# A change to a kernel

A Trainium2 kernel in Tile. Each change is traced through the code before it is run; then its result is given, and at the end why.

## The inputs

From the reference program:

~~~python
D_MODEL = 1024
BATCH = 1
SEQ = 1024
DEPTH = 1
D_MIX = 2 * D_MODEL
D_POOL = D_MIX // 2
D_MLSTM = D_MIX - D_POOL
POOL_WINDOWS = (2, 4, 8, 16)
N_POOL_GROUPS = len(POOL_WINDOWS)
POOL_GROUP_DIM = D_POOL // N_POOL_GROUPS
N_HEADS = 4
HEAD_DIM = D_MLSTM // N_HEADS
QKV_BLOCK = 4
N_QKV_BLOCKS = D_MLSTM // QKV_BLOCK
CONV_WIDTH = 5
CHUNK = 128
N_DIRS = 2
EPS = 1e-6
NEG_INF = -1e30
D_MIX_2 = D_MODEL
HEAD_DIM_2 = 64
W_A = D_MIX_2 // 4
W_B = D_MIX_2 // 4
W_C = D_MIX_2 - W_A - W_B
N_HEADS_A = W_A // HEAD_DIM_2
N_Q_HEADS = W_C // HEAD_DIM_2
GQA_GROUP = 4
N_KV_HEADS = N_Q_HEADS // GQA_GROUP
KV_W = N_KV_HEADS * HEAD_DIM_2
CONV_WIDTH_2 = 31
CONV_PAD = CONV_WIDTH_2 // 2
WINDOW = 128
BLOCK = 128
N_BUCKETS = 32
MAX_DISTANCE = 128
LN_EPS = 1e-5
NEG_INF_2 = -1e30
DEEPNORM_ALPHA = (2 * DEPTH) ** 0.25
DEEPNORM_BETA = (8 * DEPTH) ** -0.25
SPLITS = (W_A, W_A, W_A,
          W_B, W_B, W_B,
          W_C, KV_W, KV_W, W_C)
_drawn_inputs = setup_inputs
def setup_inputs(seed=0):
    out = dict(first_inputs(seed))
    for name, value in second_inputs(seed + 1).items():
        if name != "x":
            out[name + "_2"] = value
    return out
def setup_inputs(seed=0):
    import zlib
    import numpy as np
    out = dict(_drawn_inputs(seed))
    spreads = {}
    factors = {'conv_b': 3.953,
     'ln_in_b_2': 2.77,
     'gmlp_ln_g_2': 8.0,
     'gmlp_ln_b_2': 53.043,
     'b_spatial_2': 6.273,
     'conv_b_2': 8.0,
     'conv_ln_g_2': 8.0,
     'conv_ln_b_2': 39.963,
     'attn_sink_2': 64.0,
     'rel_bias_2': 5.475,
     'post_ln_b_2': 2.737}
    for name, (base, spread) in spreads.items():
        noise = np.random.default_rng([zlib.crc32(name.encode()), seed]).standard_normal(out[name].shape)
        drawn = base * np.exp(spread * noise) if base else spread * noise
        out[name] = __import__('jax').numpy.asarray(drawn.astype(out[name].dtype))
    for name, factor in factors.items():
        out[name] = (out[name] * factor).astype(out[name].dtype)
    return out
~~~

## The kernel

This version passes the check below. Parts that the changes do not touch are left out, as marked.

~~~python
import math
from contextlib import ExitStack
import numpy as np
import concourse.bass as bass
import concourse.tile as tile
from concourse import mybir
F32 = mybir.dt.float32
F32R = mybir.dt.float32r
BF16 = mybir.dt.bfloat16
AF = mybir.ActivationFunctionType
ALU = mybir.AluOpType
DRAM = bass.MemoryType.DRAM
PSUM = bass.MemoryType.PSUM
P = 128
S = 1024
NJ = S // P
D = 1024
KD = D // P
NH = 4
HD = 256
WINDOWS = (2, 4, 8, 16)
NB = 64 // 2
EPS = 1e-6
LN_EPS = 1e-5
BIG = 1e30
ALPHA = 2.0 ** 0.25
GELU_C = math.sqrt(2.0 / math.pi)
V_GIN, V_PSC, V_CB, V_MHW, V_SKIP, V_CW = 0, 8, 16, 24, 32, 40
V_CW2, V_CB2, V_CLG, V_CLB, V_EDGE = 80, 142, 144, 146, 148
NV = 208
class Net:
    def __init__(self, tc, a, out, dbg=None):
        self.tc, self.nc, self.a, self.out, self.dbg = tc, tc.nc, a, out, dbg or {}
        self.uid = 0
        self.pb = {"b": 4, "pj": 4}
    def name(self, s):
        self.uid += 1
        return f"{s}_{self.uid}"
    def pool(self, stack, name, side="left", bufs=1):
        return stack.enter_context(
            self.tc.tile_pool(name=name, bufs=bufs, side=side, reuse_waits="tile")
        )
    def t(self, pool, shape, tag, dt=F32, bufs=None):
        return pool.tile(shape, dt, tag=tag, name=self.name(tag), bufs=bufs)
    def bank(self, tag="b"):
        return self.ps.tile([P, 512], F32, tag=tag, name=self.name(tag), bufs=self.pb[tag])
    def load(self, dst, src):
        self.nc.sync.dma_start(dst, src)
    def split(self, src, hi, lo, lo_eng):
        self.nc.scalar.activation(hi, src, AF.Copy)
        lo_eng.tensor_tensor(lo, src, hi.bitcast(F32), ALU.subtract)
    def mm(self, *args, **kw):
        self.nc.tensor.matmul(*args, **kw)
    def tr(self, out, in_, n=P):
        self.nc.tensor.transpose(out, in_, self.ident[:n, :n])
    def slot(self, dt=F32):
        return self.t(self.ws, [P, KD, P], "w", dt)
    def weight(self, src, lo_eng=None):
        raw = self.slot()
        self.load(raw[:], src)
        hi = self.slot(F32R)
        lo = self.slot(F32R)
        self.split(raw[:], hi[:], lo[:], lo_eng or self.nc.gpsimd)
        return hi, lo
    def half_t(self, b, wts, xhi, xlo, h):
        whi, wlo = wts
        sl = slice(h * 512, (h + 1) * 512)
        n = 0
        for w, x in ((whi, xhi), (whi, xlo), (wlo, xhi)):
            for k in range(KD):
                self.mm(b[:], w[:, k, :], x[:, k, sl], start=n == 0, stop=n == 3 * KD - 1)
                n += 1
    def proj_t(self, src, xhi, xlo, lo_eng=None):
        wts = self.weight(src, lo_eng)
        banks = [self.bank("pj"), self.bank("pj")]
        for h in range(2):
            self.half_t(banks[h], wts, xhi, xlo, h)
        return banks
    def proj_t2(self, srcs, xhi, xlo):
        wts = [self.weight(x) for x in srcs]
        banks = [[self.bank("pj"), self.bank("pj")] for _ in srcs]
        for h in range(2):
            for b, w in zip(banks, wts):
                self.half_t(b[h], w, xhi, xlo, h)
        return banks
    def rsqrt(self, out, in_, n):
        self.nc.gpsimd.tensor_tensor(
            out, in_, self.mhalf[:, 0:1].to_broadcast([P, n]), ALU.pow
        )
    def setup(self, stack):
        nc, a = self.nc, self.a
        c = self.pool(stack, "const")
        self.ps = stack.enter_context(self.tc.tile_pool(name="ps", bufs=3, space=PSUM))
        self.dram = stack.enter_context(
            self.tc.tile_pool(name="dram", bufs=1, space=DRAM)
        )
        self.cst = self.t(c, [P, 3 * P], "cst")
        self.ident = self.cst[:, 0:P]
        self.mask = [self.cst[:, P : 2 * P], self.cst[:, 2 * P : 3 * P]]
        self.vec = self.t(c, [P, NV], "vec")
        self.mhalf = self.t(c, [P, 1], "mhalf")
        self.hvec = self.t(c, [P, V_EDGE], "hvec")
        d = self.dram
        self.d_h = d.tile([S, D], F32, name="d_h")
        self.d_x2 = d.tile([S, D], F32, name="d_x2")
        self.d_q = d.tile([KD, P, S], F32, name="d_q")
        self.d_qq = d.tile([4, P, S], F32, name="d_qq")
        self.d_v = d.tile([NJ, P, D], F32, name="d_v")
        self.d_c = d.tile([NJ, P, D], F32, name="d_c")
        self.d_wz = d.tile([KD, P, S], F32, name="d_wz")
        self.d_sk = d.tile([KD, P, S], F32, name="d_sk")
        self.d_m = d.tile([2, NJ, NH, P], F32, name="d_m")
        self.d_w = d.tile([2, NJ, NH, P], F32, name="d_w")
        self.d_dc = d.tile([2, NH, NJ], F32, name="d_dc")
        self.d_bias = d.tile([8, P, 512], F32, name="d_bias")
    def consts(self):
        nc, a = self.nc, self.a
        nc.vector.memset(self.mhalf[:], -0.5)
        self.load(self.cst[:], a["consts"])
        self.load(self.vec[:], a["vec"])
        nc.vector.tensor_scalar(self.hvec[:], self.vec[:, 0:V_EDGE], 0.5, None, ALU.mult)
# ... lines 122 to 169 left out
    def zgate(self, banks, out):
        nc = self.nc
        for h in range(2):
            sl = slice(h * 512, h * 512 + 512)
            nc.scalar.activation(out[:, sl], banks[h][:], AF.Tanh, scale=0.5)
            nc.vector.scalar_tensor_tensor(
                out[:, sl], out[:, sl], 1.0, banks[h][:], ALU.add, ALU.mult
            )
    def pool_branch(self, uhi, ulo, yhi, ylo):
        nc, a = self.nc, self.a
        PADL = 8
# ... lines 181 to 232 left out
            def zproj(g):
                zz = []
                for i in range(2):
                    banks = self.proj_t(a["w_in"][8 + 2 * g + i], uhi, ulo)
                    z = self.t(p, [P, S], "z", bufs=3)
                    self.zgate(banks, z)
                    zz.append(z)
                return zz
# ... lines 241 to 300 left out
    def mx_branch(self, uhi, ulo, cT, sts, gacc):
        nc, a = self.nc, self.a
        with ExitStack() as st:
# ... lines 304 to 307 left out
            def fold(i):
# ... lines 309 to 315 left out
                A = self.t(p, [P, P], "A", bufs=2)
# ... lines 317 to 344 left out
            def post(i, um, A, rc, rv):
                c = cT[:, i, :]
                for which, src, r, dst in ((0, um[:, 2 : S + 2], rv, self.d_v), (1, c, rc, self.d_c)):
                    stg = self.t(p, [P, NJ, P], "stg", bufs=4)
                    for j0 in range(0, NJ, 3):
# ... lines 350 to 355 left out
                        if which == 0:
                            nc.scalar.activation(stg[:, j0 : j0 + nj, :], b3[:, :, 0:P], AF.Copy)
                        else:
                            nc.vector.tensor_copy(stg[:, j0 : j0 + nj, :], b3[:, :, 0:P])
                        ga = gacc[:, j0 : j0 + nj, :]
                        if i == 0 and which == 0:
                            nc.vector.tensor_copy(ga, b3[:, :, P:144])
                        else:
                            nc.vector.tensor_tensor(ga, ga, b3[:, :, P:144], ALU.add)
                    self.load(dst[:, :, i * P : (i + 1) * P].rearrange("j p c -> p j c"), stg[:])
# ... lines 366 to 418 left out
    def gates(self, gacc, gsm):
        nc, a = self.nc, self.a
        R = 36
        DR = (slice(0, 4), slice(32, 36))
        with ExitStack() as st:
# ... lines 424 to 426 left out
            def rows(tag):
                return self.t(p, [R, NJ, P], tag)
# ... lines 429 to 455 left out
            def flat(x, d):
                v = x[DR[d]].rearrange("r j t -> r (j t)")
                return v if d == 0 else v[:, ::-1]
            for d in range(2):
                nc.vector.tensor_tensor_scan(flat(b, d), flat(mk, d), flat(rf, d), 0.0, ALU.mult, ALU.add)
# ... lines 461 to 470 left out
            for d in range(2):
                rev = slice(None, None, 1 if d == 0 else -1)
                nc.vector.tensor_tensor_scan(
                    mn[DR[d], rev], cm[DR[d], rev, ends[d]], b[DR[d], rev, ends[d]], 0.0, ALU.max, ALU.add
# ... lines 475 to 530 left out
    def ln_head_t(self, p, hs, sts, free, j):
        nc = self.nc
        tk = slice(j * P, (j + 1) * P)
        def fetch(src):
            if len(free) < 2:
                t = self.t(p, [P, KD, P], "rw", bufs=2)
                parts = [t[:, 0:4, :], t[:, 4:8, :]]
            else:
                parts = [sts[:, free.pop(0), :, :] for _ in range(2)]
            for q, x in enumerate(parts):
                self.load(x, src[4 * q : 4 * q + 4, :, tk].rearrange("k p t -> p k t"))
            return [x.rearrange("p k t -> p (k t)") for x in parts]
# ... lines 543 to 551 left out
    def mlstm(self, hs, sts, om):
        nc = self.nc
        with ExitStack() as st:
# ... lines 555 to 559 left out
            C = {}
# ... lines 561 to 563 left out
            def prep(step, d):
                j = step if d == 0 else NJ - 1 - step
                tk = slice(j * P, (j + 1) * P)
                rc = d * 4
# ... lines 568 to 607 left out
            def core(step, d, vt, pt, cn, qt):
                j = step if d == 0 else NJ - 1 - step
                rc = d * 4
                for h in range(NH):
# ... lines 612 to 623 left out
                    if step < NJ // 2:
                        nc.scalar.activation(hsl, b[:, 0:HD], AF.Copy, scale=den[:])
                    else:
                        nc.vector.scalar_tensor_tensor(hsl, b[:, 0:HD], den[:], hsl, ALU.mult, ALU.add)
                    if step == NJ - 1:
                        continue
                    x = (d * NH + h) * NJ + j
                    for k in range(2):
# ... lines 632 to 634 left out
                        if step == 0:
                            nc.scalar.activation(C[d, h][:, k, :], sb[:, 0 : HD + 2], AF.Copy)
                        else:
                            nc.vector.scalar_tensor_tensor(
                                C[d, h][:, k, :],
# ... lines 640 to 671 left out
    def ln_stats(self, p, x):
        nc = self.nc
        st6 = self.t(p, [P, 2, 6], "ls6", bufs=2)
        mv = self.t(p, [P, 2], "lmv", bufs=2)
        for q in range(2):
            nc.vector.bn_stats(st6[:, q, :], x[:, q * 512 : (q + 1) * 512])
        nc.vector.bn_aggr(mv[:], st6[:].rearrange("p a b -> p (a b)"))
        return mv
    def ln_apply(self, x, mu, rs, g, b):
        nc = self.nc
        nc.vector.scalar_tensor_tensor(x, x, mu, g, ALU.subtract, ALU.mult)
        nc.vector.scalar_tensor_tensor(x, x, rs, b, ALU.mult, ALU.add)
    def bcast_row(self, pool, r, tag):
        t = self.t(pool, [P, D], tag)
        self.load(t[:], self.a["rows"][r : r + 1, :].to_broadcast([P, D]))
        return t
    def background(self, gen):
        self.bg = gen
    def tick(self, n=None):
        while self.bg is not None and (n is None or n > 0):
            try:
                next(self.bg)
            except StopIteration:
                self.bg = None
            if n is not None:
                n -= 1
# ... lines 698 to 700 left out
        def conv():
            for i in range(2):
                cw = V_CW2 + 31 * i
                nc.vector.tensor_scalar(
                    acc[:, i, :], yps[i][:, 0:S], self.hvec[:, cw : cw + 1], self.vec[:, V_CB2 + i : V_CB2 + i + 1], ALU.mult, ALU.add
                )
                yield
                for k in range(1, 31):
                    nc.vector.scalar_tensor_tensor(
                        acc[:, i, :], yps[i][:, k : k + S], self.hvec[:, cw + k : cw + k + 1], acc[:, i, :], ALU.mult, ALU.add
                    )
                    yield
# ... lines 713 to 766 left out
    def gelu2(self, p, out, z):
        nc = self.nc
        n = z.shape[-1]
        t1 = self.t(p, [P, 512], "g1", bufs=3)[:, 0:n]
        nc.scalar.activation(t1, z, AF.Square)
        nc.vector.tensor_scalar(t1, t1, 0.044715, 1.0, ALU.mult, ALU.add)
        nc.vector.tensor_tensor(t1, t1, z, ALU.mult)
        nc.scalar.activation(t1, t1, AF.Tanh, scale=GELU_C)
        nc.vector.scalar_tensor_tensor(out, t1, 1.0, z, ALU.add, ALU.mult)
# ... lines 776 to 850 left out
    def kv_proj(self, xhi, xlo, kh, kl, vn):
        nc, a = self.nc, self.a
        banks = self.proj_t(a["w_in_2"][4], xhi, xlo)
        for flip in range(2):
            for h in range(2):
                sl = slice(h * 512, h * 512 + 512)
                for kv in range(2):
                    r = slice(kv * 64, kv * 64 + 64)
                    o = slice(64 - kv * 64, 128 - kv * 64) if flip else r
                    nc.scalar.activation(kh[o, kv, sl], banks[h][r, :], AF.Copy)
            for h in range(2):
                sl = slice(h * 512, h * 512 + 512)
                for kv in range(2):
                    r = slice(kv * 64, kv * 64 + 64)
                    o = slice(64 - kv * 64, 128 - kv * 64) if flip else r
                    nc.vector.tensor_tensor(kl[o, kv, sl], banks[h][r, :], kh[o if flip else r, kv, sl].bitcast(F32), ALU.subtract)
        self.tick(6)
        vT = self.slot()
# ... lines 869 to 874 left out
    def v_back(self, vT, vn):
        nc = self.nc
        for q in range(2):
            b = self.bank()
            for n in range(4):
                self.tr(b[:, n * P : (n + 1) * P], vT[:, 4 * q + n, :])
            b4 = b[:].rearrange("p (n g e) -> p n g e", n=4, g=2)
            hi, lo = vn[:, 4 * q : 4 * q + 4, :, 0:64], vn[:, 4 * q : 4 * q + 4, :, 64:128]
            nc.scalar.activation(hi, b4, AF.Copy)
            nc.vector.tensor_tensor(lo, b4, hi.bitcast(F32), ALU.subtract)
    def q_proj(self, i, xhi, xlo):
        nc, a = self.nc, self.a
        banks = self.proj_t(a["w_in_2"][i], xhi, xlo)
        qT = self.slot()
        for h in range(2):
            nc.scalar.activation(
                qT[:, 4 * h : 4 * h + 4, :],
                banks[h][:].rearrange("p (k t) -> p k t", t=P),
                AF.Copy,
                scale=0.125,
            )
        self.load(self.d_qq[i], qT[:].rearrange("p k t -> p (k t)"))
    def att_prep(self, p, n):
        nc = self.nc
        tq = slice(n * P, (n + 1) * P)
        ql = self.slot()[:, 0:4, :]
        self.load(ql, self.d_qq[:, :, tq].rearrange("i p t -> p i t"))
        qe = self.t(p, [P, 4, P], "qe", F32R, bufs=2)
        qo = self.t(p, [P, 4, P], "qo", F32R, bufs=2)
        lo, up = slice(0, 64), slice(64, 128)
        nc.scalar.activation(qe[lo], ql[lo], AF.Copy)
        nc.scalar.activation(qo[up], ql[up], AF.Copy)
        nc.vector.tensor_tensor(qe[up], ql[lo], qe[lo].bitcast(F32), ALU.subtract)
        nc.vector.tensor_tensor(qo[lo], ql[up], qo[up].bitcast(F32), ALU.subtract)
        small = [self.t(p, [P, 8], t, bufs=3) for t in ("mx", "sm", "nm", "es", "rd")]
        k0 = max(n - 1, 0) * P
        k1 = min(n + 2, NJ) * P
        return n, qe, qo, k0, k1 - k0, k0 - (n - 1) * P, small
    def att_scores(self, p, st, g, bias, sink, kh, kl):
        nc = self.nc
        n, qe, qo, k0, nk, bo, (mx, sm, nm, es, rd) = st
        gs = slice(4 * g, 4 * g + 4)
        sc = []
        for h in range(4 * g, 4 * g + 4):
            b = self.bank()
            q, hr = (qe, slice(0, 64)) if h % 2 == 0 else (qo, slice(64, 128))
            self.mm(b[:, 0:nk], q[:, h // 2, :], kh[:, g, k0 : k0 + nk], start=True, stop=False)
            self.mm(b[:, 0:nk], q[hr, h // 2, :], kl[hr, g, k0 : k0 + nk], start=False, stop=True)
            s = self.t(p, [P, 384], "s", bufs=8)
            nc.vector.tensor_tensor_reduce(
                out=s[:, 0:nk],
                in0=b[:, 0:nk],
                in1=bias[:, h, bo : bo + nk],
                scale=1.0,
                scalar=-BIG,
                op0=ALU.add,
                op1=ALU.max,
                accum_out=mx[:, h : h + 1],
            )
            sc.append(s)
        nc.vector.tensor_tensor(mx[:, gs], mx[:, gs], sink[:, gs], ALU.max)
        nc.vector.tensor_scalar(nm[:, gs], mx[:, gs], -1.0, None, ALU.mult)
        nc.vector.tensor_tensor(es[:, gs], sink[:, gs], mx[:, gs], ALU.subtract)
        nc.scalar.activation(es[:, gs], es[:, gs], AF.Exp)
        for i, s in enumerate(sc):
            h = 4 * g + i
            nc.scalar.activation(
                s[:, 0:nk], s[:, 0:nk], AF.Exp, bias=nm[:, h : h + 1], accum_out=sm[:, h : h + 1]
            )
        return sc
    def att_norm(self, st, g, sc):
        nc = self.nc
        n, qe, qo, k0, nk, bo, (mx, sm, nm, es, rd) = st
        gs = slice(4 * g, 4 * g + 4)
        nc.vector.tensor_tensor(rd[:, gs], sm[:, gs], es[:, gs], ALU.add)
        nc.vector.reciprocal(rd[:, gs], rd[:, gs])
        for i, s in enumerate(sc):
            h = 4 * g + i
            nc.gpsimd.tensor_scalar(s[:, 0:nk], s[:, 0:nk], rd[:, h : h + 1], 0.5, ALU.mult, ALU.mult)
    def att_tr(self, p, st, g, sc):
        nc = self.nc
        nk = st[4]
        nb = nk // P
        ph = self.t(p, [P, 3, 4, P], "ph", F32R)
        pl = self.t(p, [P, 3, 4, P], "pl", F32R)
        for i, s in enumerate(sc):
            b = self.bank()
            for q in range(nb):
                self.tr(b[:, q * P : (q + 1) * P], s[:, q * P : (q + 1) * P])
            b3 = b[:, 0:nk].rearrange("p (q t) -> p q t", t=P)
            o = (i % 2) * 2 + i // 2
            nc.scalar.activation(ph[:, 0:nb, o, :], b3, AF.Copy)
            nc.vector.tensor_tensor(pl[:, 0:nb, o, :], b3, ph[:, 0:nb, o, :].bitcast(F32), ALU.subtract)
        return ph, pl
    def att_pv(self, st, g, sc, ph, pl, vn, y2):
        nc = self.nc
        n, qe, qo, k0, nk, bo, small = st
        nb = nk // P
        ob = self.bank("pj")
        m = 0
        for x in (ph, pl):
            for q in range(nb):
                self.mm(ob[:], vn[:, k0 // P + q, g, :], x[:, q, :, :], start=m == 0, stop=m == 2 * nb - 1)
                m += 1
        t = sc[-1]
        lo, up = slice(0, 64), slice(64, 128)
        for o, i, c in ((lo, up, 0), (up, lo, 256)):
            nc.scalar.activation(t[o, 0:256], ob[i, c : c + 256], AF.Copy)
            nc.vector.tensor_tensor(t[o, 0:256], ob[o, c : c + 256], t[o, 0:256], ALU.add)
        y = y2[:, 4 + 2 * g : 6 + 2 * g, n * P : (n + 1) * P]
        nc.gpsimd.tensor_tensor(y, y, t[:, 0:256].rearrange("p (a t) -> p a t", t=P), ALU.mult)
    def att_start(self, p, kh, kl):
        a = self.a
        bias = self.t(p, [P, 8, 384], "bias")
        d = self.d_bias[:]
        self.load(
            bias[:], bass.AP(tensor=d.tensor, offset=d.offset + 127, ap=[[511, P], [P * 512, 8], [1, 384]])
        )
        sink = self.t(p, [P, 8], "sink")
        self.load(sink[:], a["sink"][None, :].to_broadcast([P, 8]))
        return bias, sink, kh, kl
    def att_out(self, p1, common, vn, y2, xhi, xlo, xst):
        nc, a = self.nc, self.a
        with ExitStack() as st:
            p = self.pool(st, "att")
            def scores(b, g):
                return self.att_scores(p, b, g, *common)
            gates = {}
            ws = {}
            def tiles(pool, c, kh):
                ws[c, kh] = [self.t(pool, [P, 4, 512], f"f{x}{c}{kh}", F32R) for x in ("hi", "lo")]
            def convert(c, kh, q, eng):
                raw = self.slot()[:].rearrange("p (m k) c -> p m k c", m=2)
                m = 4 * c + 2 * q
                self.load(raw, a["w_out_2"][m : m + 2, :, 4 * kh : 4 * kh + 4, :].rearrange("m p k c -> p m k c"))
                hi, lo = (x[:, :, q * 256 : q * 256 + 256].rearrange("p k (m c) -> p m k c", c=P) for x in ws[c, kh])
                self.split(raw, hi, lo, eng)
            def gate(i, h):
                if h == 0:
                    gates[i] = self.weight(a["w_in_2"][6 + i]), [self.bank("pj"), self.bank("pj")]
                w, banks = gates[i]
                self.half_t(banks[h], w, xhi, xlo, h)
                if h:
                    self.zgate(banks, y2[:, 4 + i, :])
            blk = [self.att_prep(p1, 0)]
            live = {}
            def unit(u):
                if u < 2 * NJ:
                    n, g = divmod(u, 2)
                    live[u] = blk[n], g, scores(blk[n], g)
                    if g == 0 and n + 1 < NJ:
                        blk.append(self.att_prep(p1, n + 1))
            def stage(u, first=None, second=None):
                if u - 1 in live:
                    pt = self.att_tr(p, *live[u - 1])
                if u in live:
                    self.att_norm(*live[u])
                if first:
                    first()
                if u - 1 in live:
                    self.att_pv(*live.pop(u - 1), *pt, vn, y2)
                unit(u + 1)
                if second:
                    second()
            unit(0)
            gate(0, 0)
            gate(0, 1)
            stage(0, lambda: gate(1, 0), lambda: gate(1, 1))
            stage(1, lambda: gate(2, 0), lambda: gate(2, 1))
            tiles(self.pool(st, "w2a"), 0, 0)
            for q in range(2):
                convert(0, 0, q, nc.gpsimd)
            stage(2, lambda: (gate(3, 0), gate(3, 1)))
            xst.close()
            r = self.pool(st, "w2", side="right")
            for c, kh in ((0, 1), (1, 0), (1, 1)):
                tiles(r, c, kh)
            for q in range(2):
                convert(0, 1, q, nc.vector)
            pg, pb = self.bcast_row(r, 3, "row3"), self.bcast_row(r, 4, "row4")
            def start(j):
                yh, yl = self.slot(F32R), self.slot(F32R)
                self.split(y2[:, :, j * P : (j + 1) * P], yh[:], yl[:], nc.gpsimd)
                x = self.t(r, [P, D], "x2l", bufs=2)
                self.load(x[:], self.d_x2[j * P : (j + 1) * P, :])
                return yh, yl, x
            def part(c, kh, yh, yl, x):
                if kh == 0:
                    gates[c] = self.bank("pj")
                b = gates[c]
                hi, lo = ws[c, kh]
                n = 12 * kh
                for yy, w in ((yh, hi), (yh, lo), (yl, hi)):
                    for k in range(4):
                        self.mm(b[:], yy[:, 4 * kh + k, :], w[:, k, :], start=n == 0, stop=n == 3 * KD - 1)
                        n += 1
                if kh:
                    sl = slice(c * 512, c * 512 + 512)
                    nc.vector.scalar_tensor_tensor(x[:, sl], x[:, sl], ALPHA, b[:], ALU.mult, ALU.add)
            def finish(j, x):
                mv = self.ln_stats(r, x)
                ve = self.t(r, [P, 1], "lve", bufs=2)
                rs = self.t(r, [P, 1], "lrs", bufs=2)
                nc.vector.tensor_scalar(ve[:], mv[:, 1:2], LN_EPS, None, ALU.add)
                self.rsqrt(rs[:], ve[:], 1)
                for c in range(2):
                    sl = slice(c * 512, c * 512 + 512)
                    self.ln_apply(x[:, sl], mv[:, 0:1], rs[:], pg[:, sl], pb[:, sl])
                    self.load(self.out[j * P : (j + 1) * P, sl], x[:, sl])
            lag = 5
            for u in range(3, 2 * NJ + lag):
                j, c = divmod(u - lag, 2)
                if j < 0:
                    stage(u)
                    for q in range(2):
                        convert(1, u - 3, q, nc.gpsimd)
                    continue
                if c == 0:
                    y = start(j)
                stage(u, lambda: part(c, 0, *y), lambda: part(c, 1, *y))
                if c:
                    finish(j, y[2])
    def build(self):
        with ExitStack() as top:
            self.setup(top)
            self.ws = self.pool(top, "ws", bufs=6)
            hp = self.pool(top, "hp", side="right")
            ust = ExitStack()
            up = self.pool(ust, "up")
            uhi = self.t(up, [P, KD, S], "uhi", F32R)
            ulo = self.t(up, [P, KD, S], "ulo", F32R)
            self.front(uhi, ulo)
            self.bias_rows()
            with ExitStack() as st:
                yp = self.pool(st, "yp", side="right")
                yhi = self.t(hp, [P, KD, S], "big", F32R)
                ylo = self.t(yp, [P, KD, S], "ylo", F32R)
                self.pool_branch(uhi, ulo, yhi, ylo)
                self.out_pool(yhi, ylo)
            sst = ExitStack()
            gsm = self.pool(sst, "gsm", side="right")
            sts = self.t(gsm, [P, NJ, NH, P], "sts")
            cT = self.t(hp, [P, KD, S], "big")
            gap = self.pool(ust, "gap")
            gacc = self.t(gap, [P, NJ, 16], "gacc")
            self.mx_branch(uhi, ulo, cT, sts, gacc)
            self.mz_branch(uhi, ulo, cT, gacc, gsm)
            ust.close()
            hs = self.t(hp, [P, NJ, D], "big")
            with ExitStack() as st:
                om = OutM(self, st, hs)
                self.mlstm(hs, sts, om)
                sst.close()
                xst = ExitStack()
                xp = self.pool(xst, "xp", side="right")
                x2hi = self.t(xp, [P, KD, S], "x2hi", F32R)
                x2lo = self.t(xp, [P, KD, S], "x2lo", F32R)
                om.rest(x2hi, x2lo)
            y2 = self.t(hp, [P, KD, S], "big")
            with ExitStack() as keep:
                kp = self.pool(keep, "attk")
                kh = self.t(kp, [P, 2, S], "kh", F32R)
                kl = self.t(kp, [P, 2, S], "kl", F32R)
                vn = self.t(kp, [P, NJ, 2, P], "vn", F32R)
                cst = ExitStack()
                cf = self.pool(cst, "confa", side="right")
                acc = self.t(cf, [P, 2, S], "acc")
                self.conf_front(cf, x2hi, x2lo, acc)
                self.spatial(x2hi, x2lo, y2)
                p1 = self.pool(keep, "att1")
                common = self.att_start(p1, kh, kl)
                vT = self.kv_proj(x2hi, x2lo, kh, kl, vn)
                back = self.conf_back(acc)
                for i in range(4):
                    self.q_proj(i, x2hi, x2lo)
                    if i == 0:
                        self.v_back(vT, vn)
                        self.tick()
                    else:
                        next(back, None)
                for i in range(2):
                    self.zgate(self.proj_t(self.a["w_in_2"][14 + i], x2hi, x2lo), y2[:, 2 + i, :])
                    self.nc.vector.scalar_tensor_tensor(
                        y2[:, 2 + i, :], acc[:, i, :], 0.5, y2[:, 2 + i, :], ALU.mult, ALU.mult
                    )
                cst.close()
                self.att_out(p1, common, vn, y2, x2hi, x2lo, xst)
class OutM:
    def __init__(self, net, st, hs):
        self.n, self.hs, self.st = net, hs, st
        self.hp = net.pool(st, "wmh")
        self.pw = net.pool(st, "wmw")
        self.w = {}
        self.ys = {}
        self.open = {}
    def tiles(self, pool, c, kh):
        n = self.n
        self.w[c, kh] = [n.t(pool, [P, 4, 512], f"m{x}{c}{kh}", F32R) for x in ("hi", "lo")]
    def fetch(self, raws, c, kh, q):
        n = self.n
        raw = n.t(raws, [P, KD, P], "rw", bufs=2)[:].rearrange("p (m k) c -> p m k c", m=2)
        n.load(raw, n.a["w_out"][1, 4 * c + 2 * q : 4 * c + 2 * q + 2, :, 4 * kh : 4 * kh + 4, :].rearrange("m p k c -> p m k c"))
        return raw
    def convert(self, raw, c, kh, q, eng):
        hi, lo = (
            x[:, :, q * 256 : q * 256 + 256].rearrange("p k (m c) -> p m k c", c=P) for x in self.w[c, kh]
        )
        self.n.split(raw, hi, lo, eng)
    def start(self, j):
        n = self.n
        yh, yl = n.slot(F32R), n.slot(F32R)
        n.split(self.hs[:, j, :].rearrange("p (k t) -> p k t", t=P), yh[:], yl[:], n.nc.gpsimd)
        self.ys[j] = [yh, yl, None]
    def fetch_h(self, j):
        n = self.n
        h = n.t(self.hp, [P, D], "h", bufs=2)
        n.load(h[:], n.d_h[j * P : (j + 1) * P, :])
        self.ys[j][2] = h
    def part(self, j, c, kh):
        n = self.n
        yh, yl, _ = self.ys[j]
        if kh == 0:
            self.open[j, c] = n.bank("pj")
        b = self.open[j, c]
        hi, lo = self.w[c, kh]
        i = 12 * kh
        for yy, w in ((yh, hi), (yh, lo), (yl, hi)):
            for k in range(4):
                n.mm(b[:], yy[:, 4 * kh + k, :], w[:, k, :], start=i == 0, stop=i == 23)
                i += 1
    def add(self, j, c):
        h = self.ys[j][2]
        sl = slice(c * 512, c * 512 + 512)
        self.n.nc.vector.tensor_tensor(h[:, sl], h[:, sl], self.open.pop((j, c))[:], ALU.add)
    def half(self, j, c):
        self.part(j, c, 0)
        self.part(j, c, 1)
        self.add(j, c)
    def finish(self, j):
        n, nc = self.n, self.n.nc
        h = self.ys[j][2]
        p = self.hp
        go, g2, b2 = self.rows
        ss = n.t(p, [P, 2], "ss", bufs=2)
        for c in range(2):
            sl = slice(c * 512, c * 512 + 512)
            nc.scalar.activation(n.bank()[:], h[:, sl], AF.Square, accum_out=ss[:, c : c + 1])
        nc.vector.tensor_tensor(h[:], h[:], go[:], ALU.mult)
        mv = n.ln_stats(p, h)
        v = n.t(p, [P, 3], "v", bufs=2)
        nc.vector.tensor_tensor(v[:, 0:1], ss[:, 0:1], ss[:, 1:2], ALU.add)
        nc.vector.tensor_scalar(v[:, 0:1], v[:, 0:1], 1.0 / D, EPS, ALU.mult, ALU.add)
        nc.vector.reciprocal(v[:, 1:2], v[:, 0:1])
        nc.vector.tensor_scalar(v[:, 1:2], mv[:, 1:2], v[:, 1:2], LN_EPS, ALU.mult, ALU.add)
        n.rsqrt(v[:, 0:2], v[:, 0:2], 2)
        nc.vector.tensor_tensor(v[:, 2:3], v[:, 0:1], v[:, 1:2], ALU.mult)
        n.ln_apply(h[:], mv[:, 0:1], v[:, 2:3], g2[:], b2[:])
        n.load(n.d_x2[j * P : (j + 1) * P, :], h[:])
    def xpose(self, j):
        n, nc = self.n, self.n.nc
        h = self.ys[j][2]
        tk = slice(j * P, (j + 1) * P)
        for q in range(2):
            b = n.bank()
            for k in range(4):
                n.tr(b[:, k * P : (k + 1) * P], h[:, (4 * q + k) * P : (4 * q + k + 1) * P])
            b3 = b[:].rearrange("p (k t) -> p k t", t=P)
            hi = self.xhi[:, 4 * q : 4 * q + 4, tk]
            nc.scalar.activation(hi, b3, AF.Copy)
            nc.vector.tensor_tensor(self.xlo[:, 4 * q : 4 * q + 4, tk], b3, hi.bitcast(F32), ALU.subtract)
    def early(self, raws):
        n = self.n
        for c, kh in ((0, 0), (0, 1), (1, 0)):
            self.tiles(self.pw, c, kh)
            for q in range(2):
                self.convert(self.fetch(raws, c, kh, q), c, kh, q, n.nc.gpsimd if q else n.nc.vector)
                yield
        for j in (4, 3):
            self.start(j)
            self.fetch_h(j)
            self.half(j, 0)
            yield
        self.start(5)
        self.last = [self.fetch(raws, 1, 1, q) for q in range(2)]
    def bridge(self):
        n = self.n
        p = n.pool(self.st, "wmc")
        self.tiles(p, 1, 1)
        for q in range(2):
            self.convert(self.last[q], 1, 1, q, n.nc.vector)
        self.part(4, 1, 0)
        self.part(3, 1, 0)
        yield
        self.part(5, 0, 0)
        self.part(5, 0, 1)
        self.part(5, 1, 0)
        yield
        self.rows = [n.bcast_row(p, r, f"row{r}") for r in range(3)]
    def rest(self, xhi, xlo):
        self.xhi, self.xlo = xhi, xlo
        order = (4, 3, 5, 2, 1, 0, 6, 7)
        for i, j in enumerate(order):
            if i >= 2:
                self.fetch_h(j)
            if i >= 3:
                self.half(j, 0)
                self.half(j, 1)
            else:
                self.part(j, 1, 1)
                if i == 2:
                    self.add(j, 0)
                self.add(j, 1)
            if i + 3 < NJ:
                self.start(order[i + 3])
            self.finish(j)
            if i:
                self.xpose(order[i - 1])
        self.xpose(order[-1])
def _layout(i):
    f = np.float32
    def arr(n):
        return np.asarray(i[n])
    def mt(w):
        k, m = w.shape
        return w.reshape(k // P, P, m // P, P).transpose(2, 1, 0, 3)
# ... lines 1300 to 1309 left out
    def blk(w, tr):
        if tr:
            w = w.transpose(0, 2, 1)
        r = np.zeros((KD, P, P), f)
        w = w.reshape(KD, 32, 4, 4)
        for n in range(32):
            r[:, 4 * n : 4 * n + 4, 4 * n : 4 * n + 4] = w[:, n]
        return r
# ... lines 1318 to 1321 left out
    def ch(a):
        return np.asarray(a).reshape(-1, P).T
# ... lines 1324 to 1332 left out
    out["vec"] = np.concatenate(
        [
            ch(arr("norm_in_g")[0]), ch(arr("pool_scale")[0]), ch(arr("conv_b")[0]), ch(arr("mh_norm_w")[0]),
            ch(arr("skip_w")[0]), cw, cw2, ch(arr("conv_b_2")[0]), ch(arr("conv_ln_g_2")[0]),
            ch(arr("conv_ln_b_2")[0]), np.tile(edge.reshape(1, 60), (P, 1)),
# ... lines 1338 to 1359 left out
def kernel(**inputs):
    import concourse.bacc as bacc
    from concourse.bass_utils import run_bass_kernel_spmd
    data = _layout(inputs)
    nc = bacc.Bacc("TRN2", target_bir_lowering=False, num_devices=1)
    arrays, aps = {}, {}
    for n, a in data.items():
        arrays[f"in_{n}_dram"] = a
        aps[n] = nc.dram_tensor(f"in_{n}_dram", a.shape, mybir.dt.from_np(a.dtype), kind="ExternalInput").ap()
    out = nc.dram_tensor("out_0_dram", (S, D), F32, kind="ExternalOutput").ap()
# ... lines 1370 to 1374 left out
~~~

## The check

Each version is built for the chip and then run in the instruction-level simulator with its race detector on. The run must end, and the outputs must be finite and agree with the reference within bounds. A version can fail by a data race, a semaphore race, a deadlock, NaN or inf, wrong values, a read of memory that it has not written, or a refusal by the build. The simulator fills memory that was never written with NaN and refuses most reads of bytes that still belong to an earlier tile. Tile gives a tile its slot at its first write; tiles of one tag take their slots in the order in which the code first writes them, while other ready work may be reordered; a deadlock over slots is found when the kernel is built.

## Change 1, to the kernel above

~~~diff
--- before.py
+++ after.py
@@ -1081,19 +1081,20 @@
                     sl = slice(c * 512, c * 512 + 512)
                     self.ln_apply(x[:, sl], mv[:, 0:1], rs[:], pg[:, sl], pb[:, sl])
                     self.load(self.out[j * P : (j + 1) * P, sl], x[:, sl])
-            lag = 5
+            lag = 4
             for u in range(3, 2 * NJ + lag):
                 j, c = divmod(u - lag, 2)
                 if j < 0:
                     stage(u)
+                else:
+                    if c == 0:
+                        y = start(j)
+                    stage(u, lambda: part(c, 0, *y), lambda: part(c, 1, *y))
+                    if c:
+                        finish(j, y[2])
+                if u < 5:
                     for q in range(2):
-                        convert(1, u - 3, q, nc.gpsimd)
-                    continue
-                if c == 0:
-                    y = start(j)
-                stage(u, lambda: part(c, 0, *y), lambda: part(c, 1, *y))
-                if c:
-                    finish(j, y[2])
+                        convert(1, u - 3, q, nc.vector)
     def build(self):
         with ExitStack() as top:
             self.setup(top)
~~~

### Trace

1. The diff, in order.
   - Hunk 1a: `lag = 5` becomes `lag = 4`. It sets the loop range and `divmod(u - lag, 2)`, and so the trip in which `start`, `part` and `finish` run for each block.
   - Hunk 1b: the `continue` form becomes if/else. The `j < 0` arm now holds only `stage(u)`.
   - Hunk 1c: the conversions of `ws[1, 0]` and `ws[1, 1]` move under `if u < 5`, after either arm. Their low-part engine changes from `nc.gpsimd` to `nc.vector`. They touch tag "w" (6 slots) and tiles `fhi10`, `flo10`, `fhi11`, `flo11`.

2. Trip counts. `range(3, 2 * NJ + lag)` is now 3..19.
   - u=3: `divmod(-1, 2)` = (-1, 1), so only `stage(3)`, then `convert(1, 0, q, nc.vector)` for q=0,1.
   - u=4: (0, 0), so `start(0)`, stage with `part(0, 0)` and `part(0, 1)`, then `convert(1, 1, q, ...)`.
   - u=5: (0, 1), with `part(1, 0)`, `part(1, 1)` and `finish(0)`.
   - u=12: (4, 0). u=18: (7, 0). u=19: (7, 1) and `finish(7)`.
   
   All eight blocks get c=0 and c=1 once, and no j reaches 8. In the old version u=3 gave (-1, 0) and u=4 gave (-1, 1), so the conversions ran on the same two trips. The name `y` is set at u=4 before any lambda reads it, and each lambda runs inside its own `stage` call, so late binding of `c` and `y` does no harm.

3. Are the weights for c=1 complete before their first reader? That reader is `part(1, 0)` at u=5, through `hi, lo = ws[c, kh]`.
   - `ws[1, 0]` is written at u=3 in halves `q * 256 : q * 256 + 256`, so columns 0..255 and 256..511 are both filled.
   - `ws[1, 1]` is written the same way at the end of u=4, after `part(0, 1)` and before the u=5 stage.
   
   The kh index `u - 3` gives 0 and 1, as `tiles(r, c, kh)` made them. At u=4 the parts read `ws[0, 0]` and `ws[0, 1]`, both converted before the loop. Each read follows its writes in code, and Tile records them as dependencies.

4. Is y2 finished when `start(j)` reads it one trip earlier? `start(j)` runs at u=2j+4, before `stage(u)`. The attention product for units 2j and 2j+1 is written by `nc.gpsimd.tensor_tensor(y, y, t..., ALU.mult)` in `att_pv`, which `stage(u)` calls for unit u-1.
   - Unit 2j+1 is handled in stage(2j+2).
   - j=0: stages 1 and 2, against start at u=4.
   - j=4: stages 9 and 10, against u=12.
   - j=7: unit 15 in stage(16), against u=18.
   
   One whole stage still lies between them. The gates `y2[:, 4 + i, :]` come from `zgate` no later than stage(2), and channels 0..3 come from before `att_out`. The split therefore reads final values, since the writes stand earlier in code for the same tile.

5. Slots of tag "w". From u=3 the first writes come in this order: a3 (`att_prep(3)`, through `unit(4)`), r10q0, r10q1, yh0, yl0, r11q0, r11q1, a4 (`unit(6)` in stage 5), yh1, yl1, a5 (`unit(8)` in stage 7).
   - Could the new raws, standing between yh0 and its last reader at u=5, starve? yh0 and yl0 are held until `part(1, 1)` at u=5, which needs r11q0 and r11q1 converted.
   - When r11q0 is first written, the tiles whose readers lie later in code are only yh0 and yl0. Adding the two raws makes four of six.
   - In the rest of u=5, yh0, yl0 and a4 are live. At u=6, yh0 and yl0 are done in code order, and yh1 takes the fifth place after yh0.
   - Even in strict rotation, yl1 follows yh0 by 7-2+1 = 6 places, counting yl0, r, r, a4, yh1, yl1. It would wait for yh0, whose last reader stands in u=5, before `start(1)`.
   
   No first write waits for a reader that stands after it, so no cycle can form over this tag.

6. The other rotating tags.
   - "x2l" has two buffers. `start(j)` at 2j+4 and `finish(j)` at 2j+5 leave one block open at a time.
   - "pj" has four banks. `gates[c] = self.bank("pj")` opens one in `first`, `att_pv` takes `ob`, and the second part closes the first. That is two at once, as each trip pairs `first` and `second` in the same stage.
   - "s" has eight buffers, and "b" banks are taken only in `att_scores` and `att_tr`. The new lag does not alter the order of `att_tr`, `att_norm`, `att_pv` and `unit`.
   - The `gates` keys 0 and 1 are now overwritten from u=4. The last `gate` call is in stage(2), so nothing reads the old pairs.

7. Accumulation in `part`. kh=0 has n=0..11 with `start=n == 0`; kh=1 has n=12..23 with `stop=n == 3 * KD - 1` = 23. Between the two, `att_pv` writes `ob`, which is another bank. The Trainium skill's PSUM page says a first_mm matmul clears the bits of its own 2 KiB bank only, so the partial sum in `gates[c]` keeps its bits. The hunk leaves this arrangement as it was, apart from which attention unit is interleaved.

8. The engine change. `split` issues `lo_eng.tensor_tensor(lo, src, hi.bitcast(F32), ALU.subtract)`. Both inputs and the output are SBUF tiles starting at partition 0, with m, k, c as free dims [2, 4, 128]. `convert(0, 1, q, nc.vector)` issues the same form.
   - The Vector page warns of two SBUF inputs that start in different quadrants. Here both start in quadrant 0.
   - `hi` comes from ScalarE, a cross-engine read that Tile covers with a semaphore.
   - The subtraction is fp32 on either engine for these operands, so the low part carries the same meaning.
   - Its neighbours on the vector queue are stage work of the same trip and of u+1. They share no tile with it except recycled "w" slots, whose release Tile waits for.

9. Region r. `xst.close()` precedes `r = self.pool(...)`, and that code is unchanged. The writes of `ws[1, 1]` now follow the first `x2l` load, but both are separate tags of one pool. No tile grows or is added, so space is unchanged.

10. The tail. At u=17..19 `live` is empty, and `stage` runs only the parts. At u=16, `start(6)` precedes `att_pv` of unit 15. It reads columns 768..895, while the product writes 896..1023, and block 6 was finished in stage(14). The last `finish(7)` at u=19 stores both halves of rows 896..1023, so the output is complete.

11. Weighing. No fault was found. The riskiest new access is the read of `ws[1, 1]` by `part(1, 1)` at u=5, one trip after its conversion. It is closed by `convert(1, u - 3, q, nc.vector)` standing at the end of trip 4. Next comes the earlier read of y2 in `start(j)`, closed by `att_pv` of unit 2j+1 in stage(2j+2). The omitted lines do not bear on either. The forecast is that the version will pass.

Verdict before the run: it passes the check (chance of passing: 94 in 100).

### Result

The version passed the check.

## Why change 1 passed

A near version read memory that it had not written, or went out of bounds:

~~~text
RuntimeError: Attempt to read data for sbuf tensor fhi11_1384_8729 (id: 837) accessed memory that's potentially conflicting with
  - x2hi_993_6003 (line 44, 
~~~

From that version to this one:

~~~diff
--- before.py
+++ after.py
@@ -1082,5 +1082,5 @@
                     self.ln_apply(x[:, sl], mv[:, 0:1], rs[:], pg[:, sl], pb[:, sl])
                     self.load(self.out[j * P : (j + 1) * P, sl], x[:, sl])
-            lag = 3
+            lag = 4
             for u in range(3, 2 * NJ + lag):
                 j, c = divmod(u - lag, 2)
@@ -1095,5 +1095,5 @@
                 if u < 5:
                     for q in range(2):
-                        convert(1, u - 3, q, nc.gpsimd)
+                        convert(1, u - 3, q, nc.vector)
     def build(self):
         with ExitStack() as top:
~~~

The change moves the first output block earlier, toward the conversion of the last weight quarter. The fragile place is `part(c, 1, *y)` for c=1, which reads `fhi11` and `flo11`. Only `convert(1, u - 3, q, ...)` with u=4 fills them, and that call stands after the stage of trip 4.

With `lag = 4`, u=4 gives `divmod(0, 2)` = (0, 0), so its stage reads only `ws[0, 0]` and `ws[0, 1]`. The c=1 parts come at u=5, after both halves q=0 and q=1 have been converted. Tile then orders the matmuls behind those writes.

The near version had `lag = 3`. There u=3 gives (0, 0) and u=4 gives (0, 1). `part(1, 1)` therefore stood in the stage of u=4, ahead of `convert(1, 1, ...)`. No write of `fhi11` preceded the read. Its bytes, in a right-side pool opened after `xst.close()`, still belonged to `x2hi`, as the message names. `part(1, 0)` at that trip was safe, since `ws[1, 0]` was filled at the end of u=3.

The rule comes from the code's own order and from the stated check that refuses bytes of an earlier tile: a dependency on a producer exists only if the producer stands before the reader.

On a chip. No chip run of this version is shown, and a pass in the simulator leaves that open.

The trace in hindsight. The forecast was right. Step 3 decided it: `ws[1, 1]` is written "after `part(0, 1)` and before the u=5 stage", the very margin that the near version lacks. Recounted: the trips run 3..19, `start(j)` falls at u=2j+4, unit 2j+1 is multiplied into `y2` in stage 2j+2, and in the tag "w" `yl1` comes six first writes after `yh0`. The pass settles the doubt about slots at the build, and those about the earlier `y2` read and the vector split in the simulator only. No step rested on left-out lines for its verdict.

To carry over. When a pipeline lag is shortened, list for each trip the last conversion of every weight tile and the first matmul that reads it, and check that the conversion stands earlier in the code, including within the same trip.
